# Cross-attention pipeline inside the query projection of after_mixer: new slot positions, and the value product and its read-out split from the slot into a later half-step on TensorE and VectorE

A Trainium2 kernel in raw Bass, reviewed for correctness before it was run.

## The reference

~~~python
import math
import jax, jax.numpy as jnp
from jax import lax
import numpy as np
D_MODEL = 1024
BATCH = 1
SEQ = 1024
DEPTH = 2
DEC_BATCH = 1
DEC_SEQ = 32
PAST_LEN = 1024
CHUNK = 64
N_MEM = 256
NORM_EPS = 1e-6
NEG_INF = -1e30
N_EVEN = (DEPTH + 1) // 2
N_ODD = DEPTH // 2
GLA_HEADS = 4
GLA_DK = 64
GLA_DV = 128
GLA_QK = GLA_HEADS * GLA_DK
GLA_V = GLA_HEADS * GLA_DV
GLA_LR = 16
GLA_TAU = 16.0
SWA_HEADS = 8
SWA_KV_HEADS = 2
SWA_GROUP = SWA_HEADS // SWA_KV_HEADS
SWA_HD = 64
WINDOW = 128
WIN_CHUNKS = WINDOW // CHUNK
N_BUCKETS = 32
MAX_DIST = 128
AB_SIZES = (GLA_QK, GLA_QK, GLA_V, GLA_V, GLA_LR, SWA_HEADS * SWA_HD, SWA_KV_HEADS * SWA_HD, SWA_KV_HEADS * SWA_HD)
AB_SPLIT = tuple(int(s) for s in np.cumsum(AB_SIZES)[:-1])
AB_IN = int(sum(AB_SIZES))
AB_OUT = GLA_V + SWA_HEADS * SWA_HD
RW_HD = 64
RW_HEADS = D_MODEL // RW_HD
RW_DECAY_LORA = 64
RW_A_LORA = 64
RW_G_LORA = 128
RW_LN_EPS = 64e-5
X_HEADS = 4
X_HD = D_MODEL // X_HEADS
D_FF = ((8 * D_MODEL + 3 * 256 - 1) // (3 * 256)) * 256
kernel_name = 'hybrid_streaming_encoder_step'
f32 = jnp.float32
def rmsnorm(x, g, eps=NORM_EPS):
    xf = x.astype(f32)
    y = xf * lax.rsqrt(jnp.mean(xf * xf, axis=-1, keepdims=True) + eps)
    return (y * g.astype(f32)).astype(x.dtype)
def t5_bias(table, lq, lk):
    rel = jnp.arange(lk)[None, :] - WINDOW - jnp.arange(lq)[:, None]
    nb = N_BUCKETS // 2
    max_exact = nb // 2
    n = jnp.abs(rel)
    nf = jnp.maximum(n, 1).astype(f32)
    large = max_exact + (jnp.log(nf / max_exact) / math.log(MAX_DIST / max_exact) * (nb - max_exact)).astype(jnp.int32)
    large = jnp.minimum(large, nb - 1)
    bucket = jnp.where(rel > 0, nb, 0) + jnp.where(n < max_exact, n, large)
    return jnp.transpose(table[bucket].astype(f32), (2, 0, 1))
def gla_chunk(S, q, k, v, loga):
    q, k, v = (t.astype(f32) for t in (q, k, v))
    L = q.shape[1]
    b = jnp.cumsum(loga, axis=1)
    causal = jnp.tril(jnp.ones((L, L), dtype=bool))[None, :, :, None, None]
    decay = jnp.exp(jnp.where(causal, b[:, :, None] - b[:, None, :], NEG_INF))
    att = jnp.einsum('bthd,bshd,btshd->bhts', q, k, decay)
    o = jnp.einsum('bhts,bshv->bthv', att, v) + jnp.einsum('bthd,bhdv->bthv', q * jnp.exp(b), S)
    b_last = b[:, -1]
    S_new = S * jnp.exp(b_last)[..., None] + jnp.einsum('bshd,bshv->bhdv', k * jnp.exp(b_last[:, None] - b), v)
    return S_new, o
def gla_scan(q, k, v, loga):
    B, T, H, _ = q.shape
    n = T // CHUNK
    def blocks(t):
        return jnp.moveaxis(t.reshape(B, n, CHUNK, H, t.shape[-1]), 1, 0)
    S0 = jnp.zeros((B, H, GLA_DK, GLA_DV), f32)
    S, o = lax.scan(lambda S, inp: gla_chunk(S, *inp), S0, (blocks(q), blocks(k), blocks(v), blocks(loga)))
    return S, jnp.moveaxis(o, 0, 1).reshape(B, T, H, GLA_DV)
def band_blocks(t):
    B, T = t.shape[:2]
    n = T // CHUNK
    tc = t.reshape(B, n, CHUNK, t.shape[2], t.shape[3])
    tp = jnp.pad(tc, ((0, 0), (WIN_CHUNKS, 0), (0, 0), (0, 0), (0, 0)))
    return jnp.concatenate([tp[:, j:j + n] for j in range(WIN_CHUNKS + 1)], axis=2)
def sink_attend(qb, kb, vb, bias, sink):
    logits = jnp.einsum('bnqkgd,bnskd->bnkgqs', qb, kb).astype(f32) * (SWA_HD ** -0.5) + bias
    s = jnp.broadcast_to(sink.astype(f32).reshape(SWA_KV_HEADS, SWA_GROUP, 1, 1), logits.shape[:-1] + (1,))
    p = jax.nn.softmax(jnp.concatenate([logits, s], axis=-1), axis=-1)[..., :-1]
    return jnp.einsum('bnkgqs,bnskd->bnqkgd', p.astype(vb.dtype), vb)
def even_mixer(h, w_in, w_a2, b_a, onorm, sink, w_out, table, gla_state, cache_k, cache_v):
    B, T, _ = h.shape
    q, k, v, g, lr, sq, sk, sv = jnp.split(h @ w_in, AB_SPLIT, axis=-1)
    q = q.reshape(B, T, GLA_HEADS, GLA_DK) * (GLA_DK ** -0.5)
    k = k.reshape(B, T, GLA_HEADS, GLA_DK)
    v = v.reshape(B, T, GLA_HEADS, GLA_DV)
    loga = (jax.nn.log_sigmoid((lr @ w_a2 + b_a).astype(f32)) / GLA_TAU).reshape(B, T, GLA_HEADS, GLA_DK)
    sq = sq.reshape(B, T, SWA_KV_HEADS, SWA_GROUP, SWA_HD)
    sk = sk.reshape(B, T, SWA_KV_HEADS, SWA_HD)
    sv = sv.reshape(B, T, SWA_KV_HEADS, SWA_HD)
    if gla_state is None:
        S, o_a = gla_scan(q, k, v, loga)
        n = T // CHUNK
        lk = WINDOW + CHUNK
        qb = sq.reshape(B, n, CHUNK, SWA_KV_HEADS, SWA_GROUP, SWA_HD)
        kb, vb = band_blocks(sk), band_blocks(sv)
        key_chunk = jnp.arange(n)[:, None] - WIN_CHUNKS + jnp.arange(lk)[None, :] // CHUNK
        mask = jnp.where(key_chunk >= 0, 0.0, NEG_INF).astype(f32)[:, None, None, None, :]
        bias = t5_bias(table, CHUNK, lk).reshape(SWA_KV_HEADS, SWA_GROUP, CHUNK, lk)[None] + mask
        new_k, new_v = sk[:, -WINDOW:], sv[:, -WINDOW:]
    else:
        S, o_a = gla_chunk(gla_state.astype(f32), q, k, v, loga)
        k_all = jnp.concatenate([cache_k.astype(sk.dtype), sk], axis=1)
        v_all = jnp.concatenate([cache_v.astype(sv.dtype), sv], axis=1)
        qb, kb, vb = sq[:, None], k_all[:, None], v_all[:, None]
        bias = t5_bias(table, T, WINDOW + T).reshape(SWA_KV_HEADS, SWA_GROUP, T, WINDOW + T)[None]
        new_k, new_v = k_all[:, -WINDOW:], v_all[:, -WINDOW:]
    o_b = sink_attend(qb, kb, vb, bias, sink).reshape(B, T, SWA_HEADS * SWA_HD)
    o_a = rmsnorm(o_a, onorm).reshape(B, T, GLA_V) * jax.nn.silu(g.astype(f32))
    out = jnp.concatenate([o_a.astype(h.dtype), o_b.astype(h.dtype)], axis=-1) @ w_out
    return out, S, new_k, new_v
def wkv7_scan(S0, r, w, k, v, a, b):
    seqs = tuple(jnp.moveaxis(t.astype(f32), 1, 0) for t in (r, w, k, v, a, b))
    def step(S, inp):
        r_t, w_t, k_t, v_t, a_t, b_t = inp
        sa = jnp.einsum('bhij,bhj->bhi', S, a_t)
        S = S * w_t[:, :, None, :] + sa[..., None] * b_t[:, :, None, :] + v_t[..., None] * k_t[:, :, None, :]
        return S, jnp.einsum('bhij,bhj->bhi', S, r_t)
    S, ys = lax.scan(step, S0, seqs)
    return S, jnp.moveaxis(ys, 0, 1)
def rwkv_mixer(h, shift, S0, mu, wr, wk, wv, wo, w0, w1, w2, a0, a1, a2, g1, g2, k_k, k_a, r_k, ln_w, ln_b):
    B, T, D = h.shape
    prev = jnp.concatenate([shift[:, None].astype(h.dtype), h[:, :-1]], axis=1)
    xs = h[None] + (prev - h)[None] * mu[:, None, None, :]
    xr, xw, xk, xv, xa, xg = xs
    def heads(t):
        return t.reshape(B, T, RW_HEADS, RW_HD)
    r = heads(xr @ wr).astype(f32)
    k = heads(xk @ wk).astype(f32)
    v = heads(xv @ wv).astype(f32)
    w = -jax.nn.softplus(-(w0 + jnp.tanh(xw @ w1) @ w2).astype(f32)) - 0.5
    decay = heads(jnp.exp(-jnp.exp(w)))
    a = heads(jax.nn.sigmoid((a0 + (xa @ a1) @ a2).astype(f32)))
    g = jax.nn.sigmoid(xg @ g1) @ g2
    kk = k * k_k.astype(f32).reshape(RW_HEADS, RW_HD)
    kk = kk / jnp.maximum(jnp.linalg.norm(kk, axis=-1, keepdims=True), 1e-12)
    k = k * (1.0 + (a - 1.0) * k_a.astype(f32).reshape(RW_HEADS, RW_HD))
    S, y = wkv7_scan(S0, r, decay, k, v, -kk, kk * a)
    mean = jnp.mean(y, axis=-1, keepdims=True)
    var = jnp.mean(jnp.square(y - mean), axis=-1, keepdims=True)
    y = ((y - mean) * lax.rsqrt(var + RW_LN_EPS)).reshape(B, T, D) * ln_w + ln_b
    y = y + (jnp.sum(r * k * r_k.astype(f32), axis=-1, keepdims=True) * v).reshape(B, T, D)
    out = (y.astype(h.dtype) * g) @ wo
    return out, S, h[:, -1]
def memory_kv(mem, g, wk, wv):
    B, M, _ = mem.shape
    m = rmsnorm(mem, g)
    return (m @ wk).reshape(B, M, X_HEADS, X_HD), (m @ wv).reshape(B, M, X_HEADS, X_HD)
def cross_attn(h, mk, mv, wq, wo):
    B, T, D = h.shape
    q = (h @ wq).reshape(B, T, X_HEADS, X_HD)
    logits = jnp.einsum('bthd,bmhd->bhtm', q, mk.astype(q.dtype)).astype(f32) * (X_HD ** -0.5)
    p = jax.nn.softmax(logits, axis=-1)
    o = jnp.einsum('bhtm,bmhd->bthd', p.astype(h.dtype), mv.astype(h.dtype)).reshape(B, T, D)
    return o @ wo
def swiglu(h, w1, w3, w2):
    return (jax.nn.silu(h @ w1) * (h @ w3)) @ w2
def setup_inputs(seed: int = 0) -> dict:
    key = jax.random.key(seed)
    ks = jax.random.split(key, 48)
    D = D_MODEL
    def nrm(i, shape, s):
        return jax.random.normal(ks[i], shape, f32) * s
    def uni(i, shape, lo, hi):
        return jax.random.uniform(ks[i], shape, f32, lo, hi)
    return {
        'x_prompt': nrm(0, (BATCH, SEQ, D), 1.0),
        'x_sample': nrm(1, (DEC_BATCH, DEC_SEQ, D), 1.0),
        'cache_swa_k': nrm(2, (N_EVEN, DEC_BATCH, WINDOW, SWA_KV_HEADS, SWA_HD), 1.0),
        'cache_swa_v': nrm(3, (N_EVEN, DEC_BATCH, WINDOW, SWA_KV_HEADS, SWA_HD), 1.0),
        'state_gla': nrm(4, (N_EVEN, DEC_BATCH, GLA_HEADS, GLA_DK, GLA_DV), 0.5),
        'state_rwkv': nrm(5, (N_ODD, DEC_BATCH, RW_HEADS, RW_HD, RW_HD), 0.5),
        'state_shift': nrm(6, (N_ODD, DEC_BATCH, D), 1.0),
        'cache_mem_k': nrm(7, (DEPTH, DEC_BATCH, N_MEM, X_HEADS, X_HD), 1.0),
        'cache_mem_v': nrm(8, (DEPTH, DEC_BATCH, N_MEM, X_HEADS, X_HD), 1.0),
        'mem_prompt': nrm(9, (BATCH, N_MEM, D), 1.0),
        'rel_bias': nrm(10, (N_BUCKETS, SWA_HEADS), 0.5),
        'norm_mix': 1.0 + nrm(11, (DEPTH, D), 0.02),
        'norm_xattn': 1.0 + nrm(12, (DEPTH, D), 0.02),
        'norm_ffn': 1.0 + nrm(13, (DEPTH, D), 0.02),
        'norm_mem': 1.0 + nrm(14, (DEPTH, D), 0.02),
        'norm_final': 1.0 + nrm(15, (D,), 0.02),
        'ab_w_in': nrm(16, (N_EVEN, D, AB_IN), D ** -0.5),
        'gla_w_a2': nrm(17, (N_EVEN, GLA_LR, GLA_QK), GLA_LR ** -0.5),
        'gla_b_a': uni(18, (N_EVEN, GLA_QK), 0.5, 3.0),
        'gla_onorm': 1.0 + nrm(19, (N_EVEN, GLA_DV), 0.02),
        'swa_sink': nrm(20, (N_EVEN, SWA_HEADS), 0.5),
        'ab_w_out': nrm(21, (N_EVEN, AB_OUT, D), AB_OUT ** -0.5),
        'rw_mu': uni(22, (N_ODD, 6, D), 0.0, 1.0),
        'rw_wr': nrm(23, (N_ODD, D, D), D ** -0.5),
        'rw_wk': nrm(24, (N_ODD, D, D), D ** -0.5),
        'rw_wv': nrm(25, (N_ODD, D, D), D ** -0.5),
        'rw_wo': nrm(26, (N_ODD, D, D), D ** -0.5),
        'rw_w0': uni(27, (N_ODD, D), -6.5, -1.5),
        'rw_w1': nrm(28, (N_ODD, D, RW_DECAY_LORA), D ** -0.5),
        'rw_w2': nrm(29, (N_ODD, RW_DECAY_LORA, D), 0.1 * RW_DECAY_LORA ** -0.5),
        'rw_a0': nrm(30, (N_ODD, D), 0.1),
        'rw_a1': nrm(31, (N_ODD, D, RW_A_LORA), D ** -0.5),
        'rw_a2': nrm(32, (N_ODD, RW_A_LORA, D), 0.1 * RW_A_LORA ** -0.5),
        'rw_g1': nrm(33, (N_ODD, D, RW_G_LORA), D ** -0.5),
        'rw_g2': nrm(34, (N_ODD, RW_G_LORA, D), RW_G_LORA ** -0.5),
        'rw_kk': 0.85 + nrm(35, (N_ODD, D), 0.05),
        'rw_ka': 1.0 + nrm(36, (N_ODD, D), 0.05),
        'rw_rk': nrm(37, (N_ODD, RW_HEADS, RW_HD), 0.1),
        'rw_lnx_w': 1.0 + nrm(38, (N_ODD, D), 0.02),
        'rw_lnx_b': nrm(39, (N_ODD, D), 0.02),
        'xa_wq': nrm(40, (DEPTH, D, D), D ** -0.5),
        'xa_wk': nrm(41, (DEPTH, D, D), D ** -0.5),
        'xa_wv': nrm(42, (DEPTH, D, D), D ** -0.5),
        'xa_wo': nrm(43, (DEPTH, D, D), D ** -0.5),
        'ffn_w1': nrm(44, (DEPTH, D, D_FF), D ** -0.5),
        'ffn_w3': nrm(45, (DEPTH, D, D_FF), D ** -0.5),
        'ffn_w2': nrm(46, (DEPTH, D_FF, D), D_FF ** -0.5),
    }
def reference(x_prompt, x_sample, cache_swa_k, cache_swa_v, state_gla, state_rwkv, state_shift, cache_mem_k, cache_mem_v, mem_prompt, rel_bias, norm_mix, norm_xattn, norm_ffn, norm_mem, norm_final, ab_w_in, gla_w_a2, gla_b_a, gla_onorm, swa_sink, ab_w_out, rw_mu, rw_wr, rw_wk, rw_wv, rw_wo, rw_w0, rw_w1, rw_w2, rw_a0, rw_a1, rw_a2, rw_g1, rw_g2, rw_kk, rw_ka, rw_rk, rw_lnx_w, rw_lnx_b, xa_wq, xa_wk, xa_wv, xa_wo, ffn_w1, ffn_w3, ffn_w2):
    def run(x, mem_k, mem_v, swa_k, swa_v, gla_s, rw_s, rw_shift):
        prompt = gla_s is None
        B = x.shape[0]
        out_k, out_v, out_gla, out_rw, out_shift = [], [], [], [], []
        for l in range(DEPTH):
            i = l // 2
            h = rmsnorm(x, norm_mix[l])
            if l % 2 == 0:
                mix, S, nk, nv = even_mixer(
                    h, ab_w_in[i], gla_w_a2[i], gla_b_a[i], gla_onorm[i], swa_sink[i], ab_w_out[i], rel_bias,
                    None if prompt else gla_s[i], None if prompt else swa_k[i], None if prompt else swa_v[i])
                out_k.append(nk)
                out_v.append(nv)
                out_gla.append(S)
            else:
                shift0 = jnp.zeros((B, D_MODEL), x.dtype) if prompt else rw_shift[i]
                S0 = jnp.zeros((B, RW_HEADS, RW_HD, RW_HD), f32) if prompt else rw_s[i].astype(f32)
                mix, S, sh = rwkv_mixer(
                    h, shift0, S0, rw_mu[i], rw_wr[i], rw_wk[i], rw_wv[i], rw_wo[i], rw_w0[i], rw_w1[i], rw_w2[i],
                    rw_a0[i], rw_a1[i], rw_a2[i], rw_g1[i], rw_g2[i], rw_kk[i], rw_ka[i], rw_rk[i],
                    rw_lnx_w[i], rw_lnx_b[i])
                out_rw.append(S)
                out_shift.append(sh)
            x = x + mix.astype(x.dtype)
            x = x + cross_attn(rmsnorm(x, norm_xattn[l]), mem_k[l], mem_v[l], xa_wq[l], xa_wo[l]).astype(x.dtype)
            x = x + swiglu(rmsnorm(x, norm_ffn[l]), ffn_w1[l], ffn_w3[l], ffn_w2[l]).astype(x.dtype)
        def stack(ts):
            return jnp.stack(ts).astype(x.dtype)
        return (rmsnorm(x, norm_final), stack(out_k), stack(out_v), stack(out_gla), stack(out_rw), stack(out_shift))
    mem_kv_list = [memory_kv(mem_prompt, norm_mem[l], xa_wk[l], xa_wv[l]) for l in range(DEPTH)]
    p_mem_k = jnp.stack([kv[0] for kv in mem_kv_list])
    p_mem_v = jnp.stack([kv[1] for kv in mem_kv_list])
    y_prompt, p_swa_k, p_swa_v, p_gla, p_rwkv, p_shift = run(x_prompt, p_mem_k, p_mem_v, None, None, None, None, None)
    y_sample, s_swa_k, s_swa_v, s_gla, s_rwkv, s_shift = run(
        x_sample, cache_mem_k, cache_mem_v, cache_swa_k, cache_swa_v, state_gla, state_rwkv, state_shift)
    return (y_prompt, y_sample, p_swa_k, p_swa_v, p_gla, p_rwkv, p_shift, p_mem_k, p_mem_v, s_swa_k, s_swa_v, s_gla, s_rwkv, s_shift)
_drawn_inputs = setup_inputs
def setup_inputs(seed=0):
    import zlib
    import numpy as np
    out = dict(_drawn_inputs(seed))
    spreads = {}
    factors = {'norm_xattn': 8.0,
     'norm_ffn': 2.675,
     'norm_mem': 2.778,
     'norm_final': 23.276,
     'gla_onorm': 4.48,
     'swa_sink': 8.0,
     'rw_w1': 8.0,
     'rw_w2': 8.0,
     'rw_lnx_w': 19.17,
     'rw_lnx_b': 18.313,
     'rw_rk': 3.761}
    for name, (base, spread) in spreads.items():
        noise = np.random.default_rng([zlib.crc32(name.encode()), seed]).standard_normal(out[name].shape)
        drawn = base * np.exp(spread * noise) if base else spread * noise
        out[name] = __import__('jax').numpy.asarray(drawn.astype(out[name].dtype))
    for name, factor in factors.items():
        out[name] = (out[name] * factor).astype(out[name].dtype)
    return out
~~~

## The kernel before

This version passed the check below.

Parts that the change does not touch are left out, as marked.

~~~python
from contextlib import ExitStack, contextmanager
import numpy as np
import concourse.bass as bass
from concourse import mybir
F32 = mybir.dt.float32
F32R = mybir.dt.float32r
ALU = mybir.AluOpType
ACT = mybir.ActivationFunctionType
AX = mybir.AxisListType
ds = bass.ds
P = 128
D = 1024
KT = D // P
SEQ = 1024
DEC = 32
TOK = SEQ + DEC
BLOCKS = 3
BLK = TOK // BLOCKS
C = 32
NCH = TOK // C
NPC = SEQ // C
EPS = 1e-6
GLA_HEADS, GLA_DK, GLA_DV, GLA_LR, GLA_TAU = 4, 64, 128, 16, 16.0
GLA_QK, GLA_V = GLA_HEADS * GLA_DK, GLA_HEADS * GLA_DV
HD = 64
SWA_HEADS, SWA_KV, WINDOW, CHUNK = 8, 2, 128, 64
N_BUCKETS = 32
KEYS = WINDOW + CHUNK
NEG = -1e30
RH = 16
PAIRS = RH // 2
RW_LN_EPS = 64e-5
NM = 256
XH = 4
XD = D // XH
DFF = 2816
EXT = WINDOW + SEQ + WINDOW + CHUNK
EXT_CACHE = WINDOW + SEQ
EXT_NEW = EXT_CACHE + WINDOW
SWA_CHUNKS = SEQ // CHUNK + 1
ROW_LR = 2 * GLA_QK + 2 * GLA_V
ROW_SQ = ROW_LR + GLA_LR
ROW_SK = ROW_SQ + SWA_HEADS * HD
AB_ROWS = 2 * GLA_QK + 2 * GLA_V
R_Q, R_K, R_V, R_G = 0, 256, 512, 1024
@contextmanager
def semaphore(nc, name):
    yield nc.alloc_semaphore(name=name)
# ... lines 49 to 63 left out
def gla_scan(nc, ps, tag, first, n, q, k, v, mask_d, dec, y, state_in, state_out, ident):
    nm, pairs, NH = f"gla{tag}", GLA_HEADS // 2, GLA_HEADS
    with ExitStack() as ctx:
        sb = lambda s, *shape: ctx.enter_context(nc.sbuf_tensor(f"{nm}_{s}", [P, *shape], F32))
        sem = lambda s: ctx.enter_context(semaphore(nc, f"{nm}_{s}"))
# ... lines 69 to 177 left out
def delta_scan(nc, ps, a, ra_d, g_d, kbt_d, vt_d, tt_d, dec, y, p_out, s_out, x, x_d, ident):
    N, SLOTS = NPC + 1, 3
    with ExitStack() as ctx:
        sb = lambda s, *shape: ctx.enter_context(nc.sbuf_tensor(f"ds_{s}", [P, *shape], F32))
        sem = lambda s: ctx.enter_context(semaphore(nc, f"ds_{s}"))
        state = sb("state", 2, PAIRS, HD)
        turned = ctx.enter_context(nc.sbuf_tensor("ds_turned", [HD, 2, PAIRS, P], F32))
# ... lines 185 to 196 left out
        ROWS, REST, OPENS = 2, 3, 4
# ... lines 198 to 203 left out
        LOADS = NPC // 2 + 1
# ... lines 205 to 246 left out
        def _(pe):
# ... lines 248 to 265 left out
            for n in range(N):
                (l, sub), s = two(n), n % 2
                S = state[:, which(n)]
# ... lines 269 to 311 left out
        def _(dve):
# ... lines 313 to 325 left out
            for n in range(N):
                l, sub = two(n)
                S = state[:, which(n)]
# ... lines 329 to 371 left out
def gla_prep(nc, ab, gate, qh, kh, v, dec, keep_d, heads_d):
    with ExitStack() as ctx:
        sb = lambda s: ctx.enter_context(nc.sbuf_tensor(f"gp_{s}", [P, 2, TOK], F32))
        sem = lambda s: ctx.enter_context(semaphore(nc, f"gp_{s}"))
        q, k, zz, t, l, c = (sb(s) for s in ("q", "k", "z", "t", "l", "c"))
        of_key = ctx.enter_context(nc.sbuf_tensor("gp_of_key", [P, 2], F32))
        keep = ctx.enter_context(nc.sbuf_tensor("gp_keep", [P, TOK], F32))
        one = ctx.enter_context(nc.sbuf_tensor("gp_one", [P, 1], F32))
# ... lines 380 to 427 left out
def gla_post(nc, ps, ab, y, gain_d, ones):
    with ExitStack() as ctx:
        sb = lambda s, *shape: ctx.enter_context(nc.sbuf_tensor(f"go_{s}", [P, *shape], F32))
        sem = lambda s: ctx.enter_context(semaphore(nc, f"go_{s}"))
# ... lines 432 to 508 left out
EXT = WINDOW + SEQ + WINDOW + CHUNK
EXT_CACHE = WINDOW + SEQ
EXT_NEW = EXT_CACHE + WINDOW
SWA_CHUNKS = SEQ // CHUNK + 1
def front(nc, ps, a, o, x, h, rs, ident, ones):
    W, MT = 2 * P, NM // P
    with ExitStack() as ctx:
        sb = lambda s, *shape: ctx.enter_context(nc.sbuf_tensor(f"fr_{s}", [P, *shape], F32))
        half = lambda s, *shape: ctx.enter_context(nc.sbuf_tensor(f"fr_{s}", [P, *shape], F32R))
        sem = lambda s: ctx.enter_context(semaphore(nc, f"fr_{s}"))
# ... lines 519 to 534 left out
        N = len(units)
# ... lines 536 to 538 left out
        START, PER = (4, 7, 10), 4
# ... lines 540 to 722 left out
class Weights:
    def __init__(self, nc, ctx, name, units, groups):
        self.nc, self.units, self.groups = nc, units, groups
        self.wt = ctx.enter_context(nc.sbuf_tensor(f"{name}_w", [P, 2, KT, P], F32))
        self.wh = ctx.enter_context(nc.sbuf_tensor(f"{name}_wh", [P, 2, KT, P], F32R))
        self.wl = ctx.enter_context(nc.sbuf_tensor(f"{name}_wl", [P, 2, KT, P], F32R))
        self.landed = [ctx.enter_context(semaphore(nc, f"{name}_landed{s}")) for s in range(2)]
        self.highs = ctx.enter_context(semaphore(nc, f"{name}_highs"))
        self.lows = ctx.enter_context(semaphore(nc, f"{name}_lows"))
# ... lines 732 to 758 left out
class Groups:
    def __init__(self, nc, ctx, name, ps, units, width=BLK, ring=2 * BLOCKS):
        self.nc, self.ps, self.width, self.ring = nc, ps, width, ring
        self.done = ctx.enter_context(semaphore(nc, f"{name}_groups"))
        self.emptied = [ctx.enter_context(semaphore(nc, f"{name}_emptied{i}")) for i in range(ring)]
# ... lines 764 to 804 left out
class Rms:
    def __init__(self, nc, ctx, name, x, rs, ones, acc=None, sq=None):
        self.nc, self.x, self.rs, self.ones = nc, x, rs, ones
        sb = lambda s, *shape: ctx.enter_context(nc.sbuf_tensor(f"{name}_{s}", [P, *shape], F32))
        sem = lambda s: ctx.enter_context(semaphore(nc, f"{name}_{s}"))
# ... lines 810 to 848 left out
class Norm(Rms):
    def __init__(self, nc, ctx, name, x, parts, gain, rs, ones, acc=None, sq=None):
        super().__init__(nc, ctx, name, x, rs, ones, acc, sq)
        self.parts, self.gain = parts, gain
        self.g = ctx.enter_context(nc.sbuf_tensor(f"{name}_g", [P, KT], F32))
        self.gain_in, self.highs, self.lows = (ctx.enter_context(semaphore(nc, f"{name}_{s}"))
# ... lines 855 to 872 left out
def onto(x, g, dve, j, u, b):
    g.wait_summed(dve, j, b)
    xs = x[:, u, columns(b)]
    g.frees(g.nc.vector.tensor_tensor(xs, g.bank(j, b), xs, ALU.add), j, b)
LN_EXP = "natural_log_exp_and_others"
def after_mixer(nc, ps, a, o, x, l, ys, mix, wo, rs, ident, ones, ahead=()):
    QU, XO, FF = KT, 2 * KT, 3 * KT
    STEPS, PAIRS_, LAST_HEAD = 5, 4, (XH - 1) * 5
    N = STEPS * XH
    nf, part, mt = DFF // P, 8, NM // P
    parts = [(f0, min(part, nf - f0)) for f0 in range(0, nf, part)]
    first = [FF + 2 * f0 + KT * p for p, (f0, _) in enumerate(parts)]
    with ExitStack() as ctx:
        with nc.sbuf_tensor(f"xq{l}", [P, KT, TOK], F32, side="right") as q, \
                nc.sbuf_tensor(f"xmem{l}", [P, 2, 2, mt * D], F32, side="right") as mem:
            pass
        y2 = ctx.enter_context(nc.sbuf_tensor(f"am{l}_y", [P, 2, KT, TOK], F32R, side="right"))
        mix.close()
        ctx.enter_context(nc.cleanup_on_exit())
        h2 = ctx.enter_context(nc.sbuf_tensor(f"am{l}_h", [P, 2, KT, TOK], F32R))
        y, z = (y2[:, 0], y2[:, 1]), (h2[:, 0], h2[:, 1])
        with nc.sbuf_tensor(f"xpr{l}", [P, 2, 2, NM], F32) as pr:
            pass
        silu = ctx.enter_context(nc.sbuf_tensor(f"am{l}_silu", [P, TOK], F32))
        pt = ctx.enter_context(nc.sbuf_tensor(f"xpt{l}", [P, 4 * P], F32))
        mx, ng, ls, rc = (ctx.enter_context(nc.sbuf_tensor(f"x{s}{l}", [P, 2, 2], F32)) for s in ("mx", "ng", "ls", "rc"))
        k1, k3, k2 = (w.rearrange("(k p) n -> p k n", p=P) for w in (a["ffn_w1"][l], a["ffn_w3"][l], a["ffn_w2"][l]))
        units = [(lambda dst, u=u, w=w: w(u, dst), KT)
                 for w in (wo, plain(a["xa_wq"][l]), plain(a["xa_wo"][l])) for u in range(KT)]
        for f0, n in parts:
            for f in range(f0, f0 + n):
                for k in (k1, k3):
                    units.append((lambda dst, k=k, f=f: [(dst, k[:, :, f * P:(f + 1) * P])], KT))
            for u in range(KT):
                units.append((lambda dst, f0=f0, n=n, u=u: [(dst, k2[:, f0:f0 + n, u * P:(u + 1) * P])], n))
        groups = Groups(nc, ctx, f"am{l}", ps, units, ring=4)
        weights = groups.weights
        norm = Norm(nc, ctx, f"am{l}_q", x, z, a["norm_xattn"][l], rs, ones)
        norm2 = Norm(nc, ctx, f"am{l}_f", x, y, a["norm_ffn"][l], rs, ones, norm.acc, norm.sq)
        after = Rms(nc, ctx, f"am{l}_after", x, rs, ones, norm.acc, norm.sq)
        gate = norm.sq
        sem = lambda s: ctx.enter_context(semaphore(nc, f"am{l}_{s}"))
        y_highs, y_lows, silus, gated, highs, lows, ahead_in = (
            sem(s) for s in ("y_highs", "y_lows", "silus", "gated", "act_highs", "act_lows", "ahead_in"))
        mem_in, k_turned, k_copied, z_highs, z_lows, last_high = (
            sem(s) for s in ("mem_in", "k_turned", "k_copied", "z_highs", "z_lows", "last_high"))
        scored, maxed, negated, exped, inverted, probs, p_turned, p_copied, o_done, o_out = (
            sem(s) for s in ("scored", "maxed", "negated", "exped", "inverted", "probs", "p_turned", "p_copied",
                             "o_done", "o_out"))
        block = ctx.enter_context(nc.Block())
        sources = ((o["p_mem_k"], o["p_mem_v"]), (a["cache_mem_k"], a["cache_mem_v"]))
        by_row = lambda t: t.rearrange("p (t n) -> p t n", t=mt)
        keys, vals = [by_row(mem[:, w, 0]) for w in range(2)], [by_row(mem[:, w, 1]) for w in range(2)]
        kt = [mem[:, w, 0].rearrange("p (k m) -> p k m", k=KT) for w in range(2)]
        def step(n):
            h, c = divmod(n, STEPS)
            return (h, 0, 2, P, c * 2 * P) if c < PAIRS_ else (h, 1, 1, DEC, SEQ)
        slots = {12 * (n // STEPS + 1) + (1, 3, 6, 8, 11)[n % STEPS]: n for n in range(LAST_HEAD)}
        HALVES = 6 * KT
        @block.sync
        def _(sp):
            weights.load(sp, 0)
            weights.load(sp, 1)
            norm.load(sp)
            norm2.load(sp)
            for j in range(2, len(units)):
                weights.load(sp, j)
                if j == QU + 2:
                    sp.wait_ge(groups.done, BLOCKS * KT)
                    for w in range(2):
                        for i in range(2):
                            sp.dma_start(by_row(mem[:, w, i]),
                                         sources[w][i][l, 0].rearrange("(t p) h d -> p t (h d)", p=P)).then_inc(mem_in, 16)
                if j == FF:
                    for dst, src in ahead:
                        sp.dma_start(dst, src).then_inc(ahead_in, 16)
            if ahead:
                sp.wait_ge(ahead_in, 16 * len(ahead))
        @block.tensor
        def _(pe):
            def turn_keys(w):
                if w == 0:
                    pe.wait_ge(mem_in, 64)
                    pe.wait_ge(norm.logs, BLOCKS)
                else:
                    pe.wait_ge(k_copied, 4)
                for k in range(KT):
                    for t in range(mt):
                        mm = nc.tensor.transpose(ps[:, 4 + k // 2, (k % 2 * mt + t) * P:(k % 2 * mt + t + 1) * P],
                                                 keys[w][:, t, k * P:(k + 1) * P], ident[:])
                mm.then_inc(k_turned, 1)
            def scores(n):
                h, w, chunks, tok, t0 = step(n)
                if n == 0:
                    pe.wait_ge(k_copied, 8)
                groups.wait_emptied(pe, QU + 2 * h + 1, (t0 + chunks * tok - 1) // BLK)
                if n >= 2:
                    pe.wait_ge(exped, n - 1)
                for c in range(chunks):
                    for d in range(2):
                        mm = nc.tensor.matmul(ps[0:tok, 4 + n % 2, c * NM:(c + 1) * NM],
                                              q[:, 2 * h + d, t0 + c * tok:t0 + (c + 1) * tok], kt[w][:, 2 * h + d],
                                              start=d == 0, stop=d == 1)
                mm.then_inc(scored, 1)
            def turns(n):
                _, _, chunks, tok, _ = step(n)
                pe.wait_ge(probs, n + 1)
                if n:
                    pe.wait_ge(p_copied, n)
                else:
                    pe.wait_ge(k_copied, 8)
                for t in range(mt):
                    for c in range(chunks):
                        at = (t * chunks + c) * tok
                        mm = nc.tensor.transpose(ps[:, 6, at:at + tok], pr[0:tok, n % 2, c, t * P:(t + 1) * P],
                                                 ident[0:tok, 0:tok])
                mm.then_inc(p_turned, 1)
            def meets(n):
                h, w, chunks, tok, _ = step(n)
                m = chunks * tok
                pe.wait_ge(p_copied, n + 1)
                if n:
                    pe.wait_ge(o_out, n)
                for d in range(2):
                    for t in range(mt):
                        mm = nc.tensor.matmul(ps[:, 7, d * m:(d + 1) * m], vals[w][:, t, (2 * h + d) * P:(2 * h + d + 1) * P],
                                              pt[:, t * m:(t + 1) * m], start=t == 0, stop=t == mt - 1)
                mm.then_inc(o_done, 1)
            def slot(n):
                if n >= 2:
                    turns(n - 2)
                if n < N:
                    scores(n)
                if n >= 2:
                    meets(n - 2)
            groups.sum_across(pe, 0, y, y_lows)
            for j in range(1, QU):
                for b in range(BLOCKS):
                    groups.sum(pe, j, b, y)
            for i in range(HALVES):
                j, b, half = QU + i // 6, i // 2 % BLOCKS, i % 2
                if j == QU and half == 0:
                    norm.wait_parts(pe, b)
                groups.sum(pe, j, b, z, half * KT // 2, (half + 1) * KT // 2)
                if j == QU and half:
                    norm.total(pe, b, ps[:, 4 + b % 2, 0:BLK])
                if i in (7, 9):
                    turn_keys(i // 9)
                if i in slots:
                    slot(slots[i])
            for n in range(LAST_HEAD, N + 2):
                slot(n)
                if LAST_HEAD + 3 <= n < LAST_HEAD + 3 + BLOCKS:
                    if n == LAST_HEAD + 3:
                        pe.wait_ge(z_lows, KT - 2)
                    groups.sum(pe, XO, n - LAST_HEAD - 3, z, 0, KT - 2)
            pe.wait_ge(o_out, N)
            for b in range(BLOCKS):
                groups.sum(pe, XO, b, z, KT - 2, KT)
            for j in range(XO + 1, FF):
                for b in range(BLOCKS):
                    groups.sum(pe, j, b, z)
            for p, (f0, n) in enumerate(parts):
                for i in range(2 * n):
                    for b in range(BLOCKS):
                        if p == 0 and i == 0:
                            norm2.wait_parts(pe, b)
                        groups.sum(pe, first[p] + i, b, y)
                        if p == 0 and i == 0:
                            norm2.total(pe, b, ps[:, 4 + b % 2, 0:BLK])
                for u in range(KT):
                    for b in range(BLOCKS):
                        if u == 0:
                            pe.wait_ge(lows, BLOCKS * (f0 + n - 1) + b + 1)
                        groups.sum(pe, first[p] + 2 * n + u, b, z)
            for b in range(BLOCKS):
                after.total(pe, b, ps[:, 4 + b % 2, 0:BLK])
        @block.scalar
        def _(act):
            nc.scalar.preload_act_table_set(LN_EXP)
            def exps(n):
                _, _, chunks, tok, _ = step(n)
                s = n % 2
                act.wait_ge(negated, n + 1)
                for c in range(chunks):
                    op = nc.scalar.activation(pr[0:tok, s, c], ps[0:tok, 4 + s, c * NM:(c + 1) * NM], ACT.Exp,
                                              bias=ng[0:tok, s, c:c + 1], scale=XD ** -0.5, accum_out=ls[0:tok, s, c:c + 1])
                op.then_inc(exped, 1)
            def turned(n):
                _, _, chunks, tok, _ = step(n)
                act.wait_ge(p_turned, n + 1)
                nc.scalar.activation(pt[:, 0:mt * chunks * tok], ps[:, 6, 0:mt * chunks * tok], ACT.Copy).then_inc(p_copied, 1)
            def slot(n):
                if n >= 2:
                    turned(n - 2)
                if n < N:
                    exps(n)
            def z_high(k):
                act.wait_ge(o_out, STEPS * (k // 2 + 1))
                act.wait_ge(groups.done, BLOCKS * XO)
                nc.scalar.activation(z[0][:, k], q[:, k], ACT.Copy).then_inc(z_highs, 1)
            def norm_tiles(norm_, j, u):
                for b in range(BLOCKS):
                    groups.wait_emptied(act, j, b)
                    norm_.high(act, u, b)
                    norm_.square(act, u, b)
            for k in range(KT):
                nc.scalar.activation(y[0][:, k], ys[k], ACT.Copy).then_inc(y_highs, 1)
                if k < 2:
                    weights.high(act, k)
# ... lines 1083 to 1089 left out
            for i in range(HALVES):
                if i % 6 == 0 and i:
                    weights.high(act, QU + i // 6 + 1)
                if i in slots:
                    slot(slots[i])
            for n in range(LAST_HEAD, N + 2):
                slot(n)
                if n < LAST_HEAD + 3:
                    z_high(2 * (n - LAST_HEAD))
                    z_high(2 * (n - LAST_HEAD) + 1)
                if n == LAST_HEAD + 2:
                    weights.high(act, XO + 1)
            for j in range(XO, FF):
# ... lines 1103 to 1115 left out
                    weights.high(act, j + 2)
                    for b in range(BLOCKS):
                        groups.wait_emptied(act, j + 1, b)
                        nc.scalar.activation(z[0][:, i, columns(b)], gate[:, (f + b) % 2], ACT.Copy).then_inc(highs, 1)
                if p == len(parts) - 1:
                    nc.scalar.preload_act_table_set(LN_EXP)
                    act.wait_ge(lows, BLOCKS * nf)
                for u in range(KT):
                    weights.high(act, first[p] + 2 * n + u + 1)
                    if p == len(parts) - 1:
                        for b in range(BLOCKS):
                            groups.wait_emptied(act, first[p] + 2 * n + u, b)
                            after.square(act, u, b)
            for b in range(BLOCKS):
                after.scale(act, b, ps[:, 4 + b % 2, 0:BLK])
        @block.vector
        def _(dve):
            def copy_keys(w):
                dve.wait_ge(k_turned, w + 1)
                for g in range(4):
                    nc.vector.tensor_copy(kt[w][:, 2 * g:2 * g + 2], ps[:, 4 + g, :].rearrange("p (a t) -> p a t", a=2))\
                        .then_inc(k_copied, 1)
            def before(n):
                _, _, chunks, tok, _ = step(n)
                s = n % 2
                dve.wait_ge(scored, n + 1)
                nc.vector.tensor_reduce(mx[0:tok, s, 0:chunks], ps[0:tok, 4 + s, 0:chunks * NM]
                                        .rearrange("t (c k) -> t c k", c=chunks), AX.X, ALU.max).then_inc(maxed, 1)
                dve.wait_ge(maxed, n + 1)
                nc.vector.tensor_scalar(ng[0:tok, s, 0:chunks], mx[0:tok, s, 0:chunks], -(XD ** -0.5), None, ALU.mult)\
                    .then_inc(negated, 1)
            def divide(n):
                _, _, chunks, tok, _ = step(n)
                s = n % 2
                dve.wait_ge(exped, n + 1)
                nc.vector.reciprocal(rc[0:tok, s, 0:chunks], ls[0:tok, s, 0:chunks]).then_inc(inverted, 1)
                dve.wait_ge(inverted, n + 1)
                nc.vector.tensor_tensor(pr[0:tok, s, 0:chunks], pr[0:tok, s, 0:chunks], rc[0:tok, s, 0:chunks]
                                        .rearrange("r (c o) -> r c o", o=1).broadcast_to([tok, chunks, NM]), ALU.mult)\
                    .then_inc(probs, 1)
            def leave(n):
                h, _, chunks, tok, t0 = step(n)
                m = chunks * tok
                out = ps[:, 7, 0:2 * m].rearrange("p (d t) -> p d t", d=2)
                tiles, at = slice(2 * h, 2 * h + 2), slice(t0, t0 + m)
                dve.wait_ge(o_done, n + 1)
                if n < LAST_HEAD:
                    nc.vector.tensor_copy(q[:, tiles, at], out).then_inc(o_out, 1)
                else:
                    nc.vector.tensor_copy(z[0][:, tiles, at], out).then_inc(last_high, 1)
                    dve.wait_ge(last_high, n - LAST_HEAD + 1)
                    nc.vector.tensor_tensor(z[1][:, tiles, at], out, whole(z[0][:, tiles, at]), ALU.subtract).then_inc(o_out, 1)
            def slot(n):
                if 1 <= n <= N:
                    divide(n - 1)
                if n < N:
                    before(n)
                if n >= 2:
                    leave(n - 2)
            def z_low(k):
                dve.wait_ge(z_highs, k + 1)
                nc.vector.tensor_tensor(z[1][:, k], q[:, k], whole(z[0][:, k]), ALU.subtract).then_inc(z_lows, 1)
            def norm_tiles(norm_, j, u):
                for b in range(BLOCKS):
                    onto(x, groups, dve, j, u, b)
                    norm_.low(dve, u, b)
            for k in range(KT):
                dve.wait_ge(y_highs, k + 1)
                nc.vector.tensor_tensor(y[1][:, k], ys[k], whole(y[0][:, k]), ALU.subtract).then_inc(y_lows, 1)
                if k < 2:
                    weights.low(dve, k)
            for j in range(QU):
                if j:
                    weights.low(dve, j + 1)
                norm_tiles(norm, j, j)
            for i in range(HALVES):
                j, b = QU + i // 6, i // 2 % BLOCKS
                if i % 6 == 0:
                    weights.low(dve, j + 1)
                if i % 2:
                    groups.wait_summed(dve, j, b)
                    norm.wait_scale(dve, b)
                    groups.frees(nc.vector.tensor_tensor(q[:, j - QU, columns(b)], groups.bank(j, b), rs[:, columns(b)],
                                                         ALU.mult), j, b)
                if i in (7, 9):
                    copy_keys(i // 9)
                if i in slots:
                    slot(slots[i])
            for n in range(LAST_HEAD, N + 2):
                slot(n)
                if n < LAST_HEAD + 3:
                    z_low(2 * (n - LAST_HEAD))
                    z_low(2 * (n - LAST_HEAD) + 1)
                if n == LAST_HEAD + 2:
                    weights.low(dve, XO + 1)
            for j in range(XO, FF):
                if j > XO:
                    weights.low(dve, j + 1)
                norm_tiles(norm2, j, j - XO)
            for p, (f0, n) in enumerate(parts):
                for i in range(n):
                    j, f = first[p] + 2 * i, f0 + i
                    weights.low(dve, j + 1)
                    for b in range(BLOCKS):
                        groups.wait_summed(dve, j, b)
                        norm2.wait_scale(dve, b)
                        groups.frees(nc.vector.tensor_tensor(silu[:, columns(b)], groups.bank(j, b), rs[:, columns(b)],
                                                             ALU.mult), j, b)
                    weights.low(dve, j + 2)
                    for b in range(BLOCKS):
                        groups.wait_summed(dve, j + 1, b)
                        dve.wait_ge(gated, BLOCKS * f + b + 1)
                        groups.frees(nc.vector.tensor_tensor(gate[:, (f + b) % 2], groups.bank(j + 1, b),
                                                             silu[:, columns(b)], ALU.mult), j + 1, b)
                        dve.wait_ge(highs, BLOCKS * f + b + 1)
                        nc.vector.tensor_tensor(z[1][:, i, columns(b)], gate[:, (f + b) % 2],
                                                whole(z[0][:, i, columns(b)]), ALU.subtract).then_inc(lows, 1)
                for u in range(KT):
                    j = first[p] + 2 * n + u
                    weights.low(dve, j + 1)
                    for b in range(BLOCKS):
                        onto(x, groups, dve, j, u, b)
        @block.gpsimd
        def _(pool):
            for norm_ in (norm, norm2, after):
                norm_.set(pool)
            for norm_ in (norm, norm2):
                for u in range(KT):
                    for b in range(BLOCKS):
                        norm_.add(pool, u, b)
            for f in range(nf):
                for b in range(BLOCKS):
                    pool.wait_ge(silus, BLOCKS * f + b + 1)
                    nc.gpsimd.tensor_tensor(silu[:, columns(b)], silu[:, columns(b)], rs[:, columns(b)], ALU.mult)\
                        .then_inc(gated, 1)
            for u in range(KT):
                for b in range(BLOCKS):
                    after.add(pool, u, b)
LOG_DECAY = -float(np.exp(-0.5))
NORM_SCALE = 2.0 ** 16
LAST = BLK + 2
TP = TOK + 2
SIGMOID = "sigmoid_and_others"
MU = {"r": 0, "w": 1, "k": 2, "v": 3, "a": 4, "g": 5}
def wide(b):
    return LAST if b == BLOCKS - 1 else BLK
def low_ranks(nc, ps, a, o, x, rs, x_d, cols, weights, parts, into, mix_d, pairones):
    wT, aT, gT = into
    order = ("r", "k", "v")
    TILES = 3 * BLOCKS * KT
    SPLIT = BLOCKS * KT
    with ExitStack() as ctx:
        sb = lambda s, *shape: ctx.enter_context(nc.sbuf_tensor(f"lr_{s}", [P, *shape], F32))
        sem = lambda s: ctx.enter_context(semaphore(nc, f"lr_{s}"))
# ... lines 1270 to 1274 left out
        SLOTS = 5
# ... lines 1276 to 1512 left out
RING = 10
PIECES = ((0, 7), (7, 14), (14, 21), (21, 27), (27, 33))
QUADS = 2
def tables(nc, ps, a, x, rs, groups, parts, w_d, a_d, r_d, mix_d, beta_d, ra_d, g_d, kbt_d, vt_d, lt_d, tt_d, bonus_d, dec, ident,
# ... lines 1517 to 1519 left out
    with ExitStack() as ctx:
        sb = lambda s, *shape: ctx.enter_context(nc.sbuf_tensor(f"tb_{s}", [P, *shape], F32))
        sem = lambda s: ctx.enter_context(semaphore(nc, f"tb_{s}"))
# ... lines 1523 to 1526 left out
        V, A = sb("v", 2, TOK), sb("a", 2, TOK)
# ... lines 1528 to 1565 left out
        lt_of = lambda d, q: d[q].rearrange("h e p c s t -> (h e p c) (s t)").rearrange("(l a) x -> l a x", a=per)
        STEPS, V0 = 2 * KT, KT
        prepares = lambda s: 1 <= s <= PAIRS
        crosses = lambda s: 2 <= s <= PAIRS + 1
# ... lines 1570 to 1636 left out
        def _(sp):
# ... lines 1638 to 1660 left out
            sp.dma_start(R, pair_rows(r_d, 0)).then_inc(r_in, 16)
            for s in range(STEPS):
                q, p, u = s - 1, s - 2, s - V0
                if s + 1 < PAIRS:
# ... lines 1665 to 1710 left out
        def _(pe):
# ... lines 1712 to 1764 left out
            pe.wait_ge(ones_set, 1)
            for s in range(STEPS):
                j, q, p, u = KT + s, s - 1, s - 2, s - V0
                for b in range(BLOCKS):
# ... lines 1769 to 1790 left out
        def _(act):
# ... lines 1792 to 1885 left out
            for j in range(KT):
                if j:
                    weights.high(act, j + 1)
                for b in range(BLOCKS):
                    put_r(j, b)
                    if j == KT - 1:
                        if b == 0:
                            weights.load(act, KT + 1)
                        for k in range(KT):
                            tile_high(KT * b + k)
            for s in range(STEPS):
                q, p, u = s - 1, s - 2, s - V0
                put = (lambda b: put_k(s, b)) if u < 0 else (lambda b: put_v(u, b))
# ... lines 1899 to 1934 left out
        def _(dve):
# ... lines 1936 to 1996 left out
            done = 0
            for s in range(STEPS):
                q, p, u = s - 1, s - 2, s - V0
                weights.low(dve, KT + s + 1)
# ... lines 2001 to 2069 left out
def delta_post(nc, ps, a, y, bonus_d, g_d, pairones):
    with ExitStack() as ctx:
        sb = lambda s, *shape: ctx.enter_context(nc.sbuf_tensor(f"do_{s}", [P, *shape], F32))
        sem = lambda s: ctx.enter_context(semaphore(nc, f"do_{s}"))
# ... lines 2074 to 2153 left out
def odd_layer(nc, ps, a, o, x, rs, ident, ones, cols):
    dram = lambda name, *shape: nc.dram_tensor(f"rw_{name}_d", shape, F32, kind="Internal").ap()
# ... lines 2156 to 2160 left out
    with ExitStack() as mix:
        dec = mix.enter_context(nc.sbuf_tensor("rw_dec", [P, PAIRS, NCH], F32))
        pairones = mix.enter_context(nc.sbuf_tensor("pairones", [P, P], F32))
        with nc.cleanup_on_exit(), ExitStack() as ctx:
            parts2 = ctx.enter_context(nc.sbuf_tensor("rw_parts", [P, 2, KT, TP], F32R))
# ... lines 2166 to 2173 left out
        y = mix.enter_context(nc.sbuf_tensor("rw_y", [P, KT, TOK], F32))
# ... lines 2175 to 2184 left out
def finish(nc, ps, a, o, x, rs, ident):
    pieces = [(i * P, P, o["y_prompt"][0, i * P:(i + 1) * P, :]) for i in range(SEQ // P)]
    pieces.append((SEQ, DEC, o["y_sample"][0]))
    with nc.cleanup_on_exit(), ExitStack() as ctx:
        g = ctx.enter_context(nc.sbuf_tensor("fin_g", [P, KT], F32))
        h = ctx.enter_context(nc.sbuf_tensor("fin_h", [P, 2, KT, P], F32))
        t = ctx.enter_context(nc.sbuf_tensor("fin_t", [P, 4, D], F32))
        gain_in, normed, turned, copied = (ctx.enter_context(semaphore(nc, f"fin_{s}")) for s in
                                           ("gain_in", "normed", "turned", "copied"))
        stored = [ctx.enter_context(semaphore(nc, f"fin_stored{s}")) for s in range(4)]
# ... lines 2195 to 2238 left out
def even_products(nc, ps, a, o, h, rs, ab, gate, y, ident):
    w = a["ab_w_in"][0]
    wk = w.rearrange("(k p) n -> p k n", p=P)
    table_d = nc.dram_tensor("bias_table", (SWA_HEADS, CHUNK * (KEYS + CHUNK)), F32, kind="Internal").ap()
# ... lines 2243 to 2251 left out
    with ExitStack() as ctx:
        sb = lambda s, *shape: ctx.enter_context(nc.sbuf_tensor(f"sw_{s}", [P, *shape], F32))
        sem = lambda s: ctx.enter_context(semaphore(nc, f"sw_{s}"))
# ... lines 2255 to 2260 left out
        rel = ctx.enter_context(nc.sbuf_tensor("rel", [N_BUCKETS, SWA_HEADS], F32))
        hot = ctx.enter_context(nc.sbuf_tensor("hot", [N_BUCKETS, wide_], F32))
        row = ctx.enter_context(nc.sbuf_tensor("bias_rows", [SWA_HEADS, wide_], F32))
        b = ctx.enter_context(nc.sbuf_tensor("gate_b", [GLA_LR, 2 * P], F32))
# ... lines 2265 to 2282 left out
        HALVES = 6 * NG
# ... lines 2284 to 2561 left out
def even_layer(nc, ps, a, o, x, rs, ident, ones, ab, gate, cols):
    with ExitStack() as mix:
        with ExitStack() as at_right:
            h2 = at_right.enter_context(nc.sbuf_tensor("h0", [P, 2, KT, TOK], F32R, side="right"))
# ... lines 2566 to 2568 left out
            yb = mix.enter_context(nc.sbuf_tensor("o_b", [P, 4, TOK], F32))
            with nc.cleanup_on_exit():
                even_products(nc, ps, a, o, h, rs, ab, gate, yb, ident)
        ya = mix.enter_context(nc.sbuf_tensor("o_a", [P, 4, TOK], F32))
        dec = mix.enter_context(nc.sbuf_tensor("gla_dec", [P, 2, NCH], F32))
        with nc.cleanup_on_exit():
            with nc.sbuf_tensor("gla_qk", [P, 2, 2, 2, TOK], F32) as qk, nc.sbuf_tensor("gla_v", [P, 4, TOK], F32) as v:
# ... lines 2576 to 2590 left out
SHAPES = [(1, SEQ, D), (1, DEC, D), (1, 1, WINDOW, SWA_KV, HD), (1, 1, WINDOW, SWA_KV, HD),
# ... lines 2592 to 2594 left out
OUTS = ["y_prompt", "y_sample", "p_swa_k", "p_swa_v", "p_gla", "p_rwkv", "p_shift", "p_mem_k", "p_mem_v",
        "s_swa_k", "s_swa_v", "s_gla", "s_rwkv", "s_shift"]
def build(nc, a, o):
    def dram(name, shape):
        return nc.dram_tensor(name, shape, F32, kind="Internal").ap()
    ab = dram("ab_t", (AB_ROWS, TOK))
    gate = dram("gla_gate_t", (GLA_QK, TOK))
    with ExitStack() as top:
        top.enter_context(nc.allow_non_contiguous_dma(reason="gain and bias columns, a few KB each"))
        ps = top.enter_context(nc.psum_tensor("ps", [P, 8, 512], F32))
        x = top.enter_context(nc.sbuf_tensor("x", [P, KT, TOK], F32))
        ident = top.enter_context(nc.sbuf_tensor("ident", [P, P], F32))
        ones = top.enter_context(nc.sbuf_tensor("ones", [P, P], F32))
        rs = top.enter_context(nc.sbuf_tensor("rs", [P, TOK], F32))
        cols = top.enter_context(nc.sbuf_tensor("cols", [P, 9, KT], F32))
# ... lines 2610 to 2612 left out
_INS = ['x_prompt', 'x_sample', 'cache_swa_k', 'cache_swa_v', 'state_gla', 'state_rwkv', 'state_shift', 'cache_mem_k', 'cache_mem_v', 'mem_prompt', 'rel_bias', 'norm_mix', 'norm_xattn', 'norm_ffn', 'norm_mem', 'norm_final', 'ab_w_in', 'gla_w_a2', 'gla_b_a', 'gla_onorm', 'swa_sink', 'ab_w_out', 'rw_mu', 'rw_wr', 'rw_wk', 'rw_wv', 'rw_wo', 'rw_w0', 'rw_w1', 'rw_w2', 'rw_a0', 'rw_a1', 'rw_a2', 'rw_g1', 'rw_g2', 'rw_kk', 'rw_ka', 'rw_rk', 'rw_lnx_w', 'rw_lnx_b', 'xa_wq', 'xa_wk', 'xa_wv', 'xa_wo', 'ffn_w1', 'ffn_w3', 'ffn_w2']
def shape_constants():
# ... lines 2615 to 2618 left out
    c["c_mask"] = np.tile(half.astype(np.float32), (2, RH))
    c["c_mask_gla"] = np.tile((s <= t).astype(np.float32), (GLA_HEADS, GLA_HEADS))
    c["c_eye32"] = np.eye(C, dtype=np.float32)
    c["c_keep"] = np.tile((np.arange(TOK) % C != 0).astype(np.float32), (P, 1))
# ... lines 2623 to 2639 left out
def kernel(**inputs):
# ... lines 2641 to 2650 left out
    for name, value in arrays.items():
        a[name[3:]] = nc.dram_tensor(name, value.shape, _mybir.dt.from_np(value.dtype), kind="ExternalInput").ap()
    for name, shape in zip(OUTS, SHAPES):
        o[name] = nc.dram_tensor(f"out_{name}", shape, F32, kind="ExternalOutput").ap()
# ... lines 2655 to 2658 left out
~~~

## The change

The cross-attention steps of the first three heads are interleaved with the half-groups of the query projection. The change splits each slot in two. Transposing the probabilities and scoring the next step stay in `slot`, while the value matmul (`meets`) and its read-out (`leave`) move to `slot_end` one half-group later, so that TensorE runs projection matmuls instead of waiting for ScalarE's copy of the transposed probabilities. The slot positions move earlier to leave room for the extra half-step, and a closing `slot_end` drains the pipeline before the last head.

~~~diff
--- before.py
+++ after.py
@@ -926,9 +926,9 @@
         kt = [mem[:, w, 0].rearrange("p (k m) -> p k m", k=KT) for w in range(2)]
         def step(n):
             h, c = divmod(n, STEPS)
             return (h, 0, 2, P, c * 2 * P) if c < PAIRS_ else (h, 1, 1, DEC, SEQ)
-        slots = {12 * (n // STEPS + 1) + (1, 3, 6, 8, 11)[n % STEPS]: n for n in range(LAST_HEAD)}
+        slots = {12 * (n // STEPS + 1) + (0, 2, 5, 7, 9)[n % STEPS]: n for n in range(LAST_HEAD)}
         HALVES = 6 * KT
         @block.sync
         def _(sp):
             weights.load(sp, 0)
@@ -1002,8 +1002,9 @@
                 if n >= 2:
                     turns(n - 2)
                 if n < N:
                     scores(n)
+            def slot_end(n):
                 if n >= 2:
                     meets(n - 2)
             groups.sum_across(pe, 0, y, y_lows)
             for j in range(1, QU):
@@ -1019,10 +1020,14 @@
                 if i in (7, 9):
                     turn_keys(i // 9)
                 if i in slots:
                     slot(slots[i])
+                if i - 1 in slots:
+                    slot_end(slots[i - 1])
+            slot_end(LAST_HEAD - 1)
             for n in range(LAST_HEAD, N + 2):
                 slot(n)
+                slot_end(n)
                 if LAST_HEAD + 3 <= n < LAST_HEAD + 3 + BLOCKS:
                     if n == LAST_HEAD + 3:
                         pe.wait_ge(z_lows, KT - 2)
                     groups.sum(pe, XO, n - LAST_HEAD - 3, z, 0, KT - 2)
@@ -1169,8 +1174,9 @@
                 if 1 <= n <= N:
                     divide(n - 1)
                 if n < N:
                     before(n)
+            def slot_end(n):
                 if n >= 2:
                     leave(n - 2)
             def z_low(k):
                 dve.wait_ge(z_highs, k + 1)
@@ -1200,10 +1206,14 @@
                 if i in (7, 9):
                     copy_keys(i // 9)
                 if i in slots:
                     slot(slots[i])
+                if i - 1 in slots:
+                    slot_end(slots[i - 1])
+            slot_end(LAST_HEAD - 1)
             for n in range(LAST_HEAD, N + 2):
                 slot(n)
+                slot_end(n)
                 if n < LAST_HEAD + 3:
                     z_low(2 * (n - LAST_HEAD))
                     z_low(2 * (n - LAST_HEAD) + 1)
                 if n == LAST_HEAD + 2:
~~~

## The check

The check is the build for the chip, then a run in the instruction-level simulator with its race detector on. The run must end, and the outputs must be finite and agree with the reference within bounds. The ways it can end:

A. it passes
B. a data race: two accesses to the same memory (SBUF, PSUM or DRAM) that nothing orders, a PSUM bank conflict among them
C. a semaphore race: a wait that different increments can meet, or an increment or clear that is not ordered with a wait and can change what the wait sees
D. deadlock or hang: instructions wait on each other for ever, whether the build finds the cycle, the simulator stops, or the run times out
E. NaN or inf turns up in an output or on the way
F. wrong values: finite, but they differ from the reference by more than the check allows
G. a read of memory that was never written or still holds another tile's data, or an access out of bounds
H. the build refuses the kernel: no space, an operand or instruction that the hardware rules do not allow, or a check of the builder such as low-precision accumulation
I. the chip stops the program with an error

## The review, before the run

**Slot positions.** `LAST_HEAD` is 15 and `HALVES = 6 * KT` is 48. The new `slots` keys are 12, 14, 17, 19, 21; 24, 26, 29, 31, 33; 36, 38, 41, 43, 45. The ends fall at key + 1, the last at 46. No end coincides with a slot, and each end precedes the next slot.

**Number of calls to `slot_end`.** The last key is 45, for n = 14. At i = 46, still inside `range(48)`, `if i - 1 in slots` calls `slot_end(14)`. After the loop both TensorE and VectorE call `slot_end(LAST_HEAD - 1)`, which is `slot_end(14)` again. With the old last offset 11, the last slot sat at 47 and its end fell outside the loop, so that trailing call would have been the only one. With offset 9 it is a duplicate: `meets(12)` and `leave(12)` each run twice.

**PSUM bank 7 (least trust).** TensorE writes it in `meets` and VectorE reads it in `leave`. `pe.wait_ge(o_out, n)` protects reuse, and `dve.wait_ge(o_done, n + 1)` protects the read.
- The first `meets(12)` waits for `o_out >= 12` and raises `o_done` to 13. The first `leave(12)` then reads bank 7 and raises `o_out` to 13.
- The second `meets(12)` waits again for `o_out >= 12`, already met by `leave(11)`. Nothing makes it wait for the first `leave(12)`. Only the i = 47 half-group lies between. Its bank in the ring of four was freed four groups earlier, and its weights were made ready by i = 36, so it brings no ordering with that read.
- The second `leave(12)` waits for `o_done >= 13`, already met by the first `meets(12)`. VectorE does the i = 47 scaling and then reads bank 7, while TensorE starts its second write of that bank straight after the i = 47 matmuls. The two overlap in time as well as lacking an order. The Trainium skill's PSUM page treats a TensorE write and a VectorE read of one bank and quadrant at once as a collision.

**Counts afterwards.** `o_done` and `o_out` both run one ahead. `leave(13)` waits for 14, which the second `meets(12)` already supplied, so it can read before or during `meets(13)`. `meets(13)` waits for `o_out >= 13`, already met by the first `leave(12)`. `z_high(4)` waits for `o_out >= 15`, reached after `leave(13)`, so ScalarE may read `q` tiles 4 and 5 while `leave(14)` writes them. All these waits are `>=` and the surplus only releases them early, so there is no hang.

**Checked and safe.**
- `pt`: `meets(n-2)` is issued before `turns(n-1)`, whose `p_turned` releases the next ScalarE write.
- Bank 6: `turns` waits for `p_copied >= n`, as before.
- Banks 4 and 5: `scores(n)` waits for `exped >= n - 1`, unchanged.
- `pr`, `ls`, `ng`: their order comes from `turned`, `divide` and `before`, which keep their places in `slot`.
- `q` for the earlier slots: head h starts at i = 12(h+1). `groups.wait_emptied(pe, QU + 2 * h + 1, ...)` needs groups that VectorE frees by the preceding half-steps, so there is no cycle.
- `k_copied >= 8`: the keys are turned at i = 7 and 9, before the first slot at 12.
- ScalarE's `slot` needs no split: it handles `turned` and `exps` only and uses the same `slots` table.
- Scores run between two halves of a projection group, but in banks 4 and 5, outside the ring of four; the old positions did this too.
- Deferring `meets` past the next half-group adds no cycle, since `groups.sum` waits on an empty four groups back.

**Values.** The repeated `meets(12)` uses the same `pt`, so the repeat alone would give the same numbers. The shifted counts could give wrong numbers for step 13 or head 2, but the unordered bank 7 accesses come first. Each of `o_done` and `o_out` is incremented by one engine in order, so a semaphore race is unlikely to be the first report.

Chances: A 3%, B 86%, C 3%, D 2%, E 1%, F 3%, G 1%, H 1%, I 0%.

Forecast: B

## The result

The version failed with a data race.

~~~text
PsumBankConflict: PSUM bank conflict (core 0): DVE READ(ps) and the earlier PE WRITE(ps) both use PSUM bank 7, partitions 0-31, and nothing orders them: the earlier instruction is PE instruction #4317 and engine DVE is only synchronized with PE instructions through #4301. Two engines may not access one 2048-byte PSUM bank within the same 32-partition quadrant at the same time, reads included and whether or not their bytes overlap (here partitions 0-127 on PE and 0-127 on DVE): the bank is one single-ported RAM per partition and the hardware does not arbitrate. On trn2 the NEFF runs to completion and NRT reports TRAINIUM_NC_ERROR_TYPE_PSUM_COLLISION (NRT_EXEC_COMPLETED_WITH_ERR, code 1004), a colliding read can return corrupted data and a colliding Activation or DVE write is mostly dropped; measured for every pairing of a PE write, an Activation read or write and a DVE read or write in one block, clean across quadrants and across banks. Order the two with a semaphore wait, or put them on different banks. (neuron-cc's scheduler fences such pairs, in a pass concourse does not run; Tile serializes the accesses to each PSUM bank.)
Prior Instruction I-7818 :  PE Matmult out=[dt.float32@ps_set+3840:[[4096, 128], [1, 256]]] in=[dt.float32@xpt0_set+256:[[512, 128], [1, 256]], dt.float32@xmem0_set+3712:[[8192, 128], [1, 128]]] start_tensor_calc=False stop_tensor_calc=True tile_size=(128, 128) tile_position=(0, 0)  update:S[am0_o_done]++1
Current Instruction I-14911 : DVE TensorCopy wait:S[am0_o_done]>=13 out=[dt.float32@xq0_set+4736:[[8448, 128], [1056, 2], [1, 256]]] in=[dt.float32@ps_set+3584:[[4096, 128], [1, 512]]]  update:S[am0_o_out]++1
~~~

## The repair

A later version passed the same check. Against the failing version:

~~~diff
--- before.py
+++ after.py
@@ -1017,19 +1017,18 @@
                 groups.sum(pe, j, b, z, half * KT // 2, (half + 1) * KT // 2)
                 if j == QU and half:
                     norm.total(pe, b, ps[:, 4 + b % 2, 0:BLK])
                 if i in (7, 9):
                     turn_keys(i // 9)
                 if i in slots:
                     slot(slots[i])
                 if i - 1 in slots:
                     slot_end(slots[i - 1])
-            slot_end(LAST_HEAD - 1)
             for n in range(LAST_HEAD, N + 2):
                 slot(n)
                 slot_end(n)
                 if LAST_HEAD + 3 <= n < LAST_HEAD + 3 + BLOCKS:
                     if n == LAST_HEAD + 3:
                         pe.wait_ge(z_lows, KT - 2)
                     groups.sum(pe, XO, n - LAST_HEAD - 3, z, 0, KT - 2)
             pe.wait_ge(o_out, N)
             for b in range(BLOCKS):
@@ -1203,19 +1202,18 @@
                     norm.wait_scale(dve, b)
                     groups.frees(nc.vector.tensor_tensor(q[:, j - QU, columns(b)], groups.bank(j, b), rs[:, columns(b)],
                                                          ALU.mult), j, b)
                 if i in (7, 9):
                     copy_keys(i // 9)
                 if i in slots:
                     slot(slots[i])
                 if i - 1 in slots:
                     slot_end(slots[i - 1])
-            slot_end(LAST_HEAD - 1)
             for n in range(LAST_HEAD, N + 2):
                 slot(n)
                 slot_end(n)
                 if n < LAST_HEAD + 3:
                     z_low(2 * (n - LAST_HEAD))
                     z_low(2 * (n - LAST_HEAD) + 1)
                 if n == LAST_HEAD + 2:
                     weights.low(dve, XO + 1)
             for j in range(XO, FF):
~~~

## Which parts matter

Each of these was run through the same check:

- only the part of the repair at lines 1026 to 1026 (from `slot_end(LAST_HEAD - 1)`) of the failing version: failed with a data race ("RaceCondition: Single-core race (core 0) / WRITE(xq0) without proper synchronization with prior op WRITE(xq0) which is DVE instruction #646, but this WRITE is only synchronized with DVE instructions through #644. / Prior Instruction I-14905 : DVE TensorCopy wait:S[am0_o_done]>=13 out=[dt.float32@xq0_set+4736:[[8448, 128], [1056, 2], [1, 256]]] in=[dt.float32@ps_set+3584:[[4096, 128], [1, 512]]]  update:S[am0_o_out]++1")
- only the part of the repair at lines 1212 to 1212 (from `slot_end(LAST_HEAD - 1)`) of the failing version: failed with a data race, as before

## Why

`slot_end(LAST_HEAD - 1)` is executed twice on TensorE and twice on VectorE.

The new offsets `(0, 2, 5, 7, 9)` put the last slot, n = 14, at key 36 + 9 = 45. `HALVES` is 48, so at i = 46 the line `if i - 1 in slots:` already calls `slot_end(14)`. The line after the loop calls it again. With a last key of 47, the end would have fallen at 48, outside the loop, and the trailing call would have been the only one. On TensorE the repeat is a second `meets(12)`; on VectorE it is a second `leave(12)`.

The operands in the message fit. The output offset 4736 is 4 * 1056 + 512: tiles 4 and 5, t0 = 512, so h = 2, c = 2, step 12. The matmul's `mem` offset 3712 is 2048 + 1024 + 640: the values of head 2, t = 1, d = 1.

The order of events follows from the counts:
- The first `meets(12)` raises `o_done` to 13.
- The second waits for `o_out >= 12`, already met by `leave(11)`, so nothing holds it back until the first `leave(12)` has read bank 7.
- `leave(12)` waits for `o_done >= 13` only, which orders it behind the first write, #4301, and not behind #4317.
- The gap of 16 agrees with 12 matmuls for the half-group at i = 47 (three per k tile, inferred because the body of `groups.sum` is left out) plus the 4 of the second `meets(12)`.

The flagged read is most likely the first `leave(12)`. Before the second, VectorE passes `groups.wait_summed` at i = 47, which should order it through the end of that half-group, past #4301. The instruction names agree. The run without the TensorE repeat gives the first `leave(12)` as I-14905, six below I-14911, and that repeat holds four matmuls and two waits.

The repair deletes the trailing call on both engines. `meets` then runs for 0 to 12 in the loop and 13 to 19 after it, 20 in all, equal to `N`; `leave` does the same. Every wait again means the step it names, so this is a cure and not a way of silencing the checker.

The runs of parts show that both deletions are needed. With only the TensorE line removed, the second `leave(12)` writes the same columns of `q` as the first. Counting back from #646, the first `leave(12)`: #645 is the negation of `before(14)` and #644 its reduction, the last VectorE instruction that VectorE waits on, through `maxed`. The two writes are therefore unordered. With only the VectorE line removed, the repeated `meets(12)` still overwrites bank 7, and that run also failed with a data race.

The split into `slot` and `slot_end`, the new positions and the `slot_end(n)` in the later loops all stay in the passing version, so none of them is at fault without the trailing calls.

The evidence does not settle whether the surplus counts alone, which also meet the `o_done` wait of `leave(13)` and the later `pe.wait_ge(o_out, N)` one step early, would have given wrong values. The run stopped at the first conflict.

## On a chip

It can do harm: the Trainium skill's PSUM page says that a TensorE write and a VectorE read of one bank and quadrant at once raise `PSUM_COLLISION` (status 1004), and that the colliding read returns wrong data. Whether the two instructions coincide on a chip depends on timing and was not run. By the code, the surplus counts also release later VectorE reads of bank 7 and, through `pe.wait_ge(o_out, N)`, TensorE's reads of the last two tiles of `z` one step early.

## The review in hindsight

The deciding step was listing the slot keys as numbers and comparing the last end, 46, with the loop bound of 48: "After the loop both TensorE and VectorE call `slot_end(LAST_HEAD - 1)`, which is `slot_end(14)` again." From there the review took the two waits at their values and found that the repeated `meets(12)` waits for `o_out >= 12`, already met.

One detail is looser than the result. The review ends that argument on the second `leave(12)` and states flatly that it and the second write "overlap in time". The reported read is, by the count, most likely the first `leave(12)`, with TensorE already past its second write. The review's earlier sentence, "Nothing makes it wait for the first `leave(12)`", is the pairing that the tool reported. The timing claim was not needed, since missing order is enough.

The review also goes too far on `z_high(4)`. Its wait on `o_out` is met early, but ScalarE first runs `exps(17)`, which waits for `negated >= 18`, and VectorE raises that in `before(17)`, after `leave(14)`. An early `o_out` wait that does matter is `pe.wait_ge(o_out, N)`, which `leave(18)` already meets.

The review gave no separate place to the two unordered writes of `q` by the two `leave(12)` calls, which the run with only the TensorE line removed brought out.

## What to carry to other kernels

When a stage of a software pipeline is deferred by one trip and drained after the loop, write out the last keys against the loop bound and count how often each step runs. A drain call that is right when the last end falls outside the loop is a repeat when it falls inside.

With counting semaphores and `>=` waits, a repeated step need not hang. While no semaphore is cleared, its own waits are already met, and a later wait on a semaphore that it raises can be met one step early, so check that each step's increments happen exactly once on every engine. If the repeat stands on two engines, remove it on both: here either removal alone still raced.
